# A change to a kernel

A Trainium2 kernel in Tile. Each change is traced through the code before it is run; then its result is given, and at the end why.

## The inputs

From the reference program:

~~~python
D_MODEL = 2048
BATCH = 1
SEQ = 256
DEPTH = 1
HEAD_DIM = 64
N_MIXERS = 4
GROUP_WIDTH = D_MODEL // N_MIXERS
N_HEADS = GROUP_WIDTH // HEAD_DIM
NSA_KV_HEADS = 2
NSA_GQA = N_HEADS // NSA_KV_HEADS
CMP_LEN = 32
CMP_STRIDE = 16
SLC_LEN = 64
SLC_TOP = 16
WINDOW = 512
FORCE_BONUS = 1.0e3
N_BUCKETS = 32
MAX_DISTANCE = 1024
CONV_W = 3
CHUNK = 128
Q_BLOCK = 128
D_FF = -(-8 * D_MODEL // (3 * 256)) * 256
NEG_INF = -1.0e30
A_Q_COLS = N_HEADS * HEAD_DIM
A_KV_COLS = 6 * NSA_KV_HEADS * HEAD_DIM
A_GATE_COLS = 3 * N_HEADS
B_COLS = 3 * GROUP_WIDTH
C_COLS = 2 * GROUP_WIDTH
D_COLS = 3 * GROUP_WIDTH
SPLIT_POINTS = (A_Q_COLS, A_Q_COLS + A_KV_COLS, A_Q_COLS + A_KV_COLS + A_GATE_COLS, A_Q_COLS + A_KV_COLS + A_GATE_COLS + B_COLS, A_Q_COLS + A_KV_COLS + A_GATE_COLS + B_COLS + C_COLS)
W_IN_COLS = SPLIT_POINTS[-1] + D_COLS
CHUNK_2 = 64
D_PLE = 256
EPS = 1e-6
POOL_WIDTH = D_MODEL // 2
POOL_WINDOWS = (2, 4, 8, 16)
POOL_GROUPS = len(POOL_WINDOWS)
def setup_inputs(seed=0):
    out = dict(first_inputs(seed))
    for name, value in second_inputs(seed + 1).items():
        if name != "x":
            out[name + "_2"] = value
    return out
def setup_inputs(seed=0):
    import zlib
    import numpy as np
    out = dict(_drawn_inputs(seed))
    spreads = {}
    factors = {'q_gain': 3.347,
     'k_gain': 3.217,
     'mix_norm_gain_2': 3.833,
     'q_lat_gain_2': 8.0,
     'kv_lat_gain_2': 7.998,
     'q_norm_gain_2': 8.0,
     'k_norm_gain_2': 8.0,
     'ffn_norm_gain_2': 17.016,
     'ple_norm_gain_2': 64.0}
    for name, (base, spread) in spreads.items():
        noise = np.random.default_rng([zlib.crc32(name.encode()), seed]).standard_normal(out[name].shape)
        drawn = base * np.exp(spread * noise) if base else spread * noise
        out[name] = __import__('jax').numpy.asarray(drawn.astype(out[name].dtype))
    for name, factor in factors.items():
        out[name] = (out[name] * factor).astype(out[name].dtype)
    return out
~~~

## The kernel

This version passes the check below. Parts that the changes do not touch are left out, as marked.

~~~python
import numpy as np
import concourse.bass as bass
import concourse.tile as tile
from concourse import mybir
F32 = mybir.dt.float32
F32R = mybir.dt.float32r
BF = mybir.dt.bfloat16
I32 = mybir.dt.int32
U32 = mybir.dt.uint32
AF = mybir.ActivationFunctionType
OP = mybir.AluOpType
AX = mybir.AxisListType
T = 256
D = 2048
DFF = 5632
NEG = -1.0e30
CH = 1024
GORD = [3, 2, 1, 0]
HORD = [0, 4, 1, 5, 2, 6, 3, 7]
def blocks(w):
    k, c = w.shape
    b = w.reshape(k // 128, 128, c // 128, 128).transpose(2, 0, 1, 3).reshape(-1, 8, 128, 128)
    return np.ascontiguousarray(b.transpose(0, 2, 1, 3)).reshape(-1, 128, CH)
def rows(w, n):
    k, c = w.shape
    return np.ascontiguousarray(w.reshape(k // (128 * n), n, 128, c).transpose(0, 2, 1, 3)).reshape(-1, 128, n * c)
def cols(v):
    return v.reshape(-1, 128).T
COLS = {}
CONST = {}
def rel_bucket_np(n):
    import math
    n = np.maximum(n, 0)
    nf = np.maximum(n, 1).astype(np.float32)
    large = 16 + (np.log(nf / np.float32(16)) / np.float32(math.log(64)) * np.float32(16)).astype(np.int32)
    return np.where(n < 16, n, np.minimum(large, 31))
def layout(i):
# ... lines 38 to 65 left out
    kr = w2[:, 2048:]
    a["w_lat"] = blocks(np.concatenate([w2[:, 1536:2048], w2[:, 1024:1536], kr, kr], axis=1))
    grp = lambda w: np.concatenate([w[..., g * 256:g * 256 + 256] for g in GORD], axis=-1)
    a["w_pc"] = blocks(grp(w2[:, :1024]))
    wp = i["w_pool_2"][0][GORD]
    a["w_pool"] = np.ascontiguousarray(wp.reshape(4, 2, 128, 2, 128).transpose(0, 3, 1, 2, 4).reshape(2, 8, 128, 128)
                                       .transpose(0, 2, 1, 3)).reshape(2, 128, CH)
    uq = i["w_uq_2"][0].reshape(512, 8, 192)
    a["w_uq"] = blocks(np.concatenate([uq[:, :, :128].reshape(512, 1024), uq[:, :, 128:].reshape(512, 512)], axis=1))
    ukv = i["w_ukv_2"][0].reshape(512, 8, 256)
    a["w_uk"] = blocks(np.ascontiguousarray(ukv[:, :, :128]).reshape(512, 1024))
    uv = np.ascontiguousarray(ukv[:, :, 128:]).reshape(512, 2, 512)
    a["w_uv"] = np.concatenate([rows(uv[:, j], 2) for j in range(2)], axis=0)
    wo2 = i["w_out_2"][0]
    a["w_o2a"] = blocks(grp(wo2[:1024].T).T)
# ... lines 81 to 116 left out
    for m in range(128):
        e = m % 64
        if e < 32:
            rot[m + 32, m] = -1.0
        else:
            rot[m - 32, m] = 1.0
    inv = (10000.0 ** (-np.arange(0, 64, 2) / 64.0)).astype(f)
    t = np.arange(T)
    inv16 = np.stack([1.0 / np.minimum(np.arange(16) + 1, wd) for wd in (2, 4, 8, 16)]).astype(f)
    keep = {
        "ident": np.eye(128, dtype=f),
        "iota": np.tile(r.astype(f), (128, 1)),
        "sel2": (r[:, None] // 64 == np.arange(2)[None, :]).astype(f),
        "one": np.ones((128, 1), f),
        "invf": np.tile(inv, 4)[:, None],
        "inv16": np.tile(inv16.reshape(1, 64), (128, 1)),
# ... lines 133 to 155 left out
    a["past"] = np.tile(np.where(dist < 0, f(NEG), f(0.0)).astype(f), (8, 1))
    a["cmaskb"] = np.concatenate([(r < 64).astype(f)[None, :], np.where(r >= 64, f(NEG), f(0.0)).astype(f)[None, :]], axis=1)
    return a
class Lanes:
    def __init__(self, n):
        self.lanes = [[] for _ in range(n)]
    def add(self, lane, gen):
        self.lanes[lane].append(gen)
    def step(self):
        for lane in self.lanes:
            while lane:
                try:
                    next(lane[0])
                    break
                except StopIteration:
                    lane.pop(0)
    def finish(self, which=None):
        while any(self.lanes if which is None else [self.lanes[j] for j in which]):
            self.step()
def program(tc, A, out, stage=99, dbg=None):
    nc = tc.nc
    import contextlib
    es = contextlib.ExitStack()
    pool = lambda name, bufs, **k: es.enter_context(tc.tile_pool(name=name, bufs=bufs, **k))
    const = pool("const", 1)
    big = pool("big", 10)
    rawp = pool("rawp", 4)
    hip = pool("hip", 3)
    lop = pool("lop", 3)
    accp = pool("accp", 4, space=bass.MemoryType.PSUM)
    bgA = pool("bgA", 2, space=bass.MemoryType.PSUM)
    bgO = pool("bgO", 1, space=bass.MemoryType.PSUM)
    bgN = pool("bgN", 1, space=bass.MemoryType.PSUM)
    dram = pool("scratch", 1, space=bass.MemoryType.DRAM)
    es.enter_context(tc.manual_schedule())
    V, S, G, PE, SP = nc.vector, nc.scalar, nc.gpsimd, nc.tensor, nc.sync
    def slab(name, dt=F32):
        return big.tile([128, 4096], dt, name=name, tag="big")
    class Carve:
        def __init__(self, name, dt=F32):
            self.t, self.n = slab(name, dt), 0
        def __call__(self, *shape, p=128):
            n = int(np.prod(shape))
            assert self.n + n <= 4096, (self.n, shape)
            v = self.t[:p, self.n:self.n + n]
            self.n += n
            if len(shape) > 1:
                names = "abcd"[:len(shape)]
                v = v.rearrange("p (%s) -> p %s" % (" ".join(names), " ".join(names)),
                                **{k: s for k, s in zip(names, shape)})
            return v
    def bank(p, name):
        return p.tile([128, 512], F32, name=name, tag="bank")
    order = []
    def add(name, first=0, last=None, F=CH):
        ap = A[name]
        for j in range(first, ap.shape[0] if last is None else last):
            order.append((ap[j], ap.shape[2]))
    def add_kout(name, nk, half):
        ap = A[name]
        for j in range(nk):
            order.append((ap[j * 128:(j + 1) * 128, half * CH:(half + 1) * CH], CH))
    add("w_aq"); add("w_av"); add("w_av1"); add("w_dqk"); add("w_dv"); add("w_cu"); add("w_cv"); add("w_b")
    add("w_out1"); add("w_out2")
    if stage > 1:
        add("w_gu")
        add_kout("w_down", 44, 0); add_kout("w_down", 44, 1)
    if stage > 2:
        add("w_lat"); add("w_uk"); add("w_uv"); add("w_pc", 0, 4); add("w_uq"); add("w_pc", 4); add("w_pool")
        add("w_o2a"); add("w_o2b")
    if stage > 3:
        add("w_pq"); add("w_u")
        add_kout("w_v", 128, 0); add_kout("w_v", 128, 1)
    if stage > 4:
        add("w_pp"); add("w_pg")
    st = dict(dma=0, split=0, cur=-1, blk=8)
    raw, hi, lo = {}, {}, {}
    def dma_one(part=1):
        j = int(st["dma"])
        if j < len(order):
            src, F = order[j]
            a, b = int(st["dma"] % 1 * F), int((st["dma"] % 1 + part) * F)
            if a == 0:
                raw[j] = rawp.tile([128, CH], F32, name="raw", tag="raw")
            SP.dma_start(raw[j][:, a:b], src[:, a:b])
            st["dma"] += part
    def split_one(part=1):
        j = int(st["split"])
        if j < len(order):
            F = order[j][1]
            a, b = int(st["split"] % 1 * F), int((st["split"] % 1 + part) * F)
            if a == 0:
                hi[j] = hip.tile([128, CH], F32R, name="whi", tag="whi")
                lo[j] = lop.tile([128, CH], F32R, name="wlo", tag="wlo")
            S.copy(hi[j][:, a:b], raw[j][:, a:b])
            V.tensor_sub(lo[j][:, a:b], raw[j][:, a:b], hi[j][:, a:b].bitcast(F32))
            st["split"] += part
            if b == F:
                del raw[j]
                dma_one()
    lanes = Lanes(5)
    flags = {}
    def until(name):
        while not flags.get(name):
            lanes.step()
    def next_chunk():
        if st["cur"] >= 0:
            del hi[st["cur"]], lo[st["cur"]]
            lanes.step()
        st["cur"] += 1
        while st["split"] <= st["cur"] + 2 and st["split"] < len(order):
            split_one()
        st["blk"] = 0
        return hi[st["cur"]], lo[st["cur"]]
    def next_block():
        if st["blk"] == 8:
            next_chunk()
        j = st["blk"]
        st["blk"] += 1
        c = st["cur"]
        return hi[c][:, j * 128:(j + 1) * 128], lo[c][:, j * 128:(j + 1) * 128]
    def mm3(ps, wh, wl, xh, xl, start, stop, **k):
        PE.matmul(ps, wh, xh, start=start, stop=False, **k)
        PE.matmul(ps, wh, xl, start=False, stop=False, **k)
        PE.matmul(ps, wl, xh, start=False, stop=stop, **k)
    def project(n, kb, x, done, k0=0, lag=0, ready=None):
        xh, xl = x
        pend = []
        for j in range(n):
            ps = bank(accp, "acc")
            for k in range(kb):
                wh, wl = next_block()
                mm3(ps[:, :T], wh, wl, xh[:, k0 + k], xl[:, k0 + k], k == 0, k == kb - 1)
            pend.append((j, ps))
            while pend and (ready is None or ready() or len(pend) > 3):
                if ready is not None and not ready():
                    while not ready():
                        lanes.step()
                jj, pp = pend.pop(0)
                done(jj, pp[:, :T])
        while pend:
            while ready is not None and not ready():
                lanes.step()
            jj, pp = pend.pop(0)
            done(jj, pp[:, :T])
    def project_t(widths, n_cols, x, done):
        xh, xl = x
        ps = [bank(accp, "acc") for _ in range(2)]
        nk = sum(widths)
        k = 0
        for w in widths:
            wh, wl = next_chunk()
            for j in range(w):
                h, l = wh[:, j * n_cols:(j + 1) * n_cols], wl[:, j * n_cols:(j + 1) * n_cols]
                for tt in range(2):
                    s = slice(tt * 128, tt * 128 + 128)
                    o = ps[tt][:, :n_cols]
                    PE.matmul(o, xh[:, k, s], h, start=k == 0, stop=False)
                    PE.matmul(o, xl[:, k, s], h, start=False, stop=False)
                    PE.matmul(o, xh[:, k, s], l, start=False, stop=k == nk - 1)
                k += 1
        st["blk"] = 8
        for tt in range(2):
            done(tt, ps[tt][:, :n_cols])
    def k_outer(nk, act, evac, first=None):
        parts = dict(first or {})
        seq = [(h, k) for h in range(2) for k in range(nk)]
        for n in range(2):
            if n not in parts:
                parts[n] = act(*seq[n])
        for n, (half, k) in enumerate(seq):
# ... lines 327 to 331 left out
            for j in range(8):
                wh, wl = next_block()
                o = ps[j // 2][:, (j % 2) * T:(j % 2) * T + T]
                PE.matmul(o, wh, ah, start=(k == 0 and j % 2 == 0), stop=False, skip_group_check=True)
                PE.matmul(o, wh, al, start=False, stop=False, skip_group_check=True)
                PE.matmul(o, wl, ah, start=False, stop=(k == nk - 1), skip_group_check=True)
# ... lines 338 to 340 left out
    keep = const.tile([128, nkeep], F32, name="keep")
    colt = const.tile([128, A["cols"].shape[1]], F32, name="colt")
    K = lambda n: keep[:, CONST[n][0]:CONST[n][0] + CONST[n][1]]
    C = lambda n, j=None: colt[:, COLS[n][0]:COLS[n][0] + COLS[n][1]] if j is None else \
        colt[:, COLS[n][0] + j:COLS[n][0] + j + 1]
    ident, iota, sel2, one = K("ident"), K("iota"), K("sel2"), K("one")
    rtok = const.tile([128, 2, 2], F32, name="rtok")
    rb = const.tile([128, T], F32, name="rb")
    sm = const.tile([128, 4, 64], F32, name="sm")
    acc_sq = const.tile([128, T], F32, name="acc_sq")
    sq = const.tile([128, 2, T], F32, name="sq")
    def rsqrt(v, y, z):
        G.tensor_scalar(y.bitcast(I32), v.bitcast(I32), -0.5, float(0x5f3759df), op0=OP.mult, op1=OP.add)
        for _ in range(3):
            G.tensor_mul(z, y, y)
            G.tensor_mul(z, z, v)
            G.tensor_scalar(z, z, -0.5, 1.5, op0=OP.mult, op1=OP.add)
            G.tensor_mul(y, y, z)
    def spread(dst, col):
        PE.transpose(dst, col.to_broadcast([128, 128]), ident)
    def x_norm(name, delay=0):
        flags[name] = False
        for _ in range(delay):
            yield
        p = bank(bgN, "pn")
        for tt in range(2):
            PE.matmul(p[:, tt:tt + 1], acc_sq[:, tt * 128:tt * 128 + 128], one, start=True, stop=True)
# ... lines 368 to 373 left out
        yield
        p = bank(bgN, "pn")
        for tt in range(2):
            spread(p[:, tt * 128:tt * 128 + 128], rtok[:, tt, 0:1])
        S.copy(rb, p[:, :T])
        flags[name] = True
        yield
    def part(h, l, src, gain):
        if gain is None:
            S.copy(h, src)
            (G if flags.get("gates") else V).tensor_sub(l, src, h.bitcast(F32))
        else:
            S.activation(h, src, AF.Identity, scale=gain)
            V.scalar_tensor_tensor(l, src, gain, h.bitcast(F32), op0=OP.mult, op1=OP.subtract)
    def x_block(j, x, gain, xh, xl, squares=True):
        part(xh[:, j], xl[:, j], x[:, j], gain[:, j:j + 1])
        if squares:
            x_square(j, x[:, j])
    def x_square(j, b, acc=acc_sq):
        s = sq[:, j % 2]
        if j == 0:
            S.activation(acc, b, AF.Square)
        else:
            S.activation(s, b, AF.Square)
            G.tensor_add(acc, acc, s)
    def residual(gain, xh, xl):
        def done(j, ps):
            V.tensor_add(x[:, j], x[:, j], ps)
            if j:
                x_block(j - 1, x, gain, xh, xl)
        return done
    def view3(t, n=16):
        return t[:, :n * T].rearrange("p (k t) -> p k t", t=T)
    def par(t):
        return view3(t[0]), view3(t[1])
    x = view3(slab("x"))
    xh, xl = view3(slab("xh", F32R)), view3(slab("xl", F32R))
    X = (xh, xl)
    x2 = view3(slab("x2"))
    G.memset(sm, 0.0)
    S.activation(sm[:, 3, 0:1], sm[:, 3, 0:1], AF.Square)
    p = bank(bgN, "pn")
    for _ in range(40):
        PE.matmul(p[:, :128], sm[:, 0, 0:1].bitcast(BF)[:, 0:1].to_broadcast([128, 128]), sm[:, 0:1].bitcast(BF)[:, 0, :128],
# ... lines 418 to 420 left out
    for n, (a, b) in enumerate(loads):
        SP.dma_start(x[:, a:b], A["xt"][:, a:b])
        dma_one(0.5 if n < 2 else 1)
    SP.dma_start(keep, A["keep"])
    for n, (a, b) in enumerate(loads):
        for j in range(a, b):
            x_block(j, x, C("norm_mix"), xh, xl, False)
        if n != 3:
            split_one(0.5 if n < 2 else 1)
    for j in range(0, 16, 4):
        G.tensor_mul(x2[:, j:j + 4], x[:, j:j + 4], x[:, j:j + 4])
    def x2_sum():
        for _ in range(3):
            yield
        for n in (8, 4, 2):
            V.tensor_add(x2[:, 0:n], x2[:, 0:n], x2[:, n:2 * n])
            if n == 8:
                yield
        V.tensor_add(acc_sq, x2[:, 0], x2[:, 1])
        yield
    lanes.add(0, x2_sum())
    lanes.add(0, x_norm("n1", 0))
    cA = Carve("cA")
    q, ksw, kcv, vsw = cA(4, T), cA(2, T), cA(2, T), cA(2, T)
    oa = q
    cM = Carve("cM")
    mixc = cM(A["mixc"].shape[1])
    M = lambda n: mixc[:, CONST[n][0]:CONST[n][0] + CONST[n][1]]
# ... lines 449 to 469 left out
    def bias_gen():
# ... lines 471 to 478 left out
        for _ in range(3):
# ... lines 480 to 483 left out
        scr = dram.tile([8, 512], F32, name="scr")
        G.dma_start(scr, bv)
        G.dma_start(gw, bass.AP(tensor=scr.tensor, offset=scr.offset, ap=[[1, 128], [512, 8], [1, 384]]))
        for _ in range(4):
# ... lines 488 to 493 left out
        for tt in range(2):
            p = bank(bgA, "pa")
            a0 = 159 - 128 * tt
            pv = p[:, :120].rearrange("p (h n) -> p h n", n=15)
# ... lines 498 to 502 left out
    def w1_gen():
        while not flags.get("n1"):
            yield
        G.dma_start(w1.rearrange("p i a e -> p (i a e)"), A["cmp1"])
        G.dma_start(w2.rearrange("p i d -> p (i d)"), A["cmp2"])
        G.tensor_copy(zb[:, :, :, 32:34], C("cpos").rearrange("p (i a h) -> p i a h", i=2, a=8))
        yield
    lanes.add(1, bias_gen())
    lanes.add(3, w1_gen())
    def pairs(fn, dst, tag, acc):
        banks = []
        def po(b):
            if not banks:
                banks.append(bank(bgO, "po"))
            return banks[0][:, b % 2 * T:b % 2 * T + T]
        def lane(j):
            for b in range(4):
                yield from fn(j, b, lambda b=b: po(b))
                n = flags[(tag, b)] = flags.get((tag, b), 0) + 1
                if n == 2:
                    S.copy(dst[:, b], po(b))
                    x_square(b, po(b), acc)
                    flags[(tag, "done", b)] = True
                while b and not flags.get((tag, "done", b - 1)):
                    yield
        return lane
    def group_norm(o, gain, h, l, c, wait=None, name=None, acc=None):
        while wait is not None and not flags.get(wait):
            yield
        if acc is None:
            acc = c[:, 0]
            for j in range(2):
# ... lines 535 to 538 left out
        yield
        p = bank(bgN, "pn")
        for tt in range(2):
            PE.matmul(p[:, tt:tt + 1], acc[:, tt * 128:tt * 128 + 128], one, start=True, stop=True)
# ... lines 543 to 546 left out
        yield
        p = bank(bgN, "pn")
        for tt in range(2):
            spread(p[:, tt * 128:tt * 128 + 128], sm[:, 1, 2 + tt:3 + tt])
# ... lines 551 to 558 left out
        flags[name] = True
        yield
    def a_done(j, ps):
        if j < 4:
            S.activation(sq6[:, j], ps, AF.Square)
            V.tensor_scalar(q[:, j], ps, C("q_gain"), 0.125, op0=OP.mult, op1=OP.mult)
        elif j < 6:
            S.activation(sq6[:, j], ps, AF.Square)
            V.tensor_scalar(ksw[:, j - 4], ps, C("k_gain"), None, op0=OP.mult)
        else:
            V.tensor_mul(kcv[:, j - 6], ps, rb)
    project(8, 16, X, a_done, ready=lambda: flags.get("n1"))
    def cmp_keys():
        for h in range(2):
            for g in range(2):
                G.dma_start(zz[64 * h:64 * h + 64, :, g, 0:T - h], kcv[64 * g:64 * g + 64, :, h:T])
        for _ in range(3):
# ... lines 576 to 579 left out
        yield
        p = bank(bgN, "pn")
        for i in range(2):
            for a in range(8):
                PE.matmul(p[:, 34 * i:34 * i + 34], w1[:, i, a], zb[:, i, a], start=a == 0, stop=a == 7)
        S.copy(zs, p[:, :68].rearrange("p (i n) -> p i n", i=2))
        yield
        p = bank(bgN, "pn")
        for i in range(2):
            o = p[:64, 32 * i:32 * i + 31]
# ... lines 590 to 600 left out
        yield
        p = bank(bgN, "pn")
        for g in range(2):
            PE.matmul(p[64 * g:64 * g + 64, :15], w2[:, 0], h1[:, 0, g, :15], start=True, stop=True)
# ... lines 605 to 609 left out
        yield
        p = bank(bgN, "pn")
        PE.matmul(p[:15, :2], ksq[:, :15], sel2, start=True, stop=True)
        v, y, t = sm[:15, 0, 36:38], sm[:15, 1, 36:38], sm[:15, 2, 36:38]
# ... lines 614 to 617 left out
        yield
        p = bank(bgN, "pn")
        PE.transpose(p[:, :15], widec[:15], ident[:15, :15])
        V.tensor_mul(kc[:, :15], kc[:, :15], p[:, :15])
# ... lines 622 to 624 left out
    def qk_norm():
        p = bank(bgN, "pn")
        for tt in range(2):
            for j in range(6):
# ... lines 629 to 640 left out
        for i in range(2):
# ... lines 642 to 644 left out
            yield
            p = bank(bgN, "pn")
            for tt in range(2):
                PE.transpose(p[:, tt * 128:tt * 128 + 128], wide[:, tt], ident)
# ... lines 649 to 652 left out
    def av_done(tt, ps):
        S.activation(vsw[:, tt], ps[:, :256], AF.Identity, scale=rtok[:, tt, 0:1])
        e = sm[:, 3, tt * 24:tt * 24 + 24]
        V.tensor_scalar(e, ps[:, 256:280], rtok[:, tt, 0:1], None, op0=OP.mult)
        S.activation(e, e, AF.Exp, scale=-1.0)
        V.tensor_scalar(e, e, 1.0, None, op0=OP.add)
        V.reciprocal(gate[:, tt], e)
        flags["av"] = tt == 1
    project_t([3] * 5 + [1], 280, X, av_done)
    def cmp_probs():
        while not (flags.get("kc") and flags.get("av")):
            yield
        for j in range(2):
            p = bank(bgA, "pa")
            r = slice(64 * j, 64 * j + 64)
            for tt in range(2):
# ... lines 669 to 673 left out
        P = pc[:, :, :, :15]
# ... lines 675 to 677 left out
        V.tensor_reduce(m, P, axis=AX.X, op=OP.max)
        V.tensor_sub(P, P, m[:, :, :, None].to_broadcast([128, 2, 8, 15]))
        S.activation(P, P, AF.Exp)
        yield
        V.tensor_reduce(s, P, axis=AX.X, op=OP.add)
        V.reciprocal(s, s)
        V.tensor_mul(s, s, gate[:, :, 0:24:3])
        G.tensor_mul(P, P, M("cmask").rearrange("p (t h n) -> p t h n", t=2, h=8)[:, :, :, :15])
        G.tensor_mul(P, P, s[:, :, :, None].to_broadcast([128, 2, 8, 15]))
        yield
        flags["cmp"] = True
    nt = {}
    def nsa(j, b, po):
        while not (flags.get("qk") and flags.get("av")):
            yield
        if "c" not in nt:
            nt["c"] = Carve("nsat")
        if j not in nt:
            c = nt["c"]
            nt[j] = (c(2, T), c(5, 128), c(4, 2))
        s_, pt_, ss = nt[j]
        h = 2 * b + j
        r = slice(64 * j, 64 * j + 64)
        for tt in range(2):
            ns = 128 * (tt + 1)
            u0 = 128 if tt == 0 else 0
            p = bank(bgA, "pa")
            pv = p.rearrange("p (b s) -> p b s", b=2)[:, :, :ns]
            PE.matmul(pv, q[r, b, tt * 128:tt * 128 + 128], ksw[r, :, :ns], start=True, stop=True)
            sv = s_[:, :, :ns]
            V.scalar_tensor_tensor(sv, pv, rq[:, tt, h:h + 1], bias[:, h:h + 1, u0:u0 + ns].to_broadcast([128, 2, ns]),
                                   op0=OP.mult, op1=OP.add)
            V.tensor_reduce(ss[:, 0], sv, axis=AX.X, op=OP.max)
            G.tensor_scalar(ss[:, 1], ss[:, 0], -1.0, None, op0=OP.mult)
            yield
            for i in range(2):
                S.activation(sv[:, i], sv[:, i], AF.Exp, bias=ss[:, 1, i:i + 1], accum_out=ss[:, 2, i:i + 1])
            yield
            V.reciprocal(ss[:, 3], ss[:, 2])
            V.tensor_mul(ss[:, 3], ss[:, 3], gate[:, tt, h * 3 + 1:h * 3 + 3])
            for i in range(2):
                V.tensor_scalar(sv[:, i], sv[:, i], ss[:, 3, i:i + 1], None, op0=OP.mult)
            yield
            p = bank(bgA, "pa")
            for i in range(2):
                for k in range(tt + 1):
                    PE.transpose(p[:, (i * (tt + 1) + k) * 128:(i * (tt + 1) + k) * 128 + 128],
                                 s_[:, i, k * 128:k * 128 + 128], ident)
            nn = 2 * (tt + 1)
            S.copy(pt_[:, :nn], p[:, :nn * 128].rearrange("p (a t) -> p a t", t=128))
            if not flags.get("cmp"):
                while not flags.get("cmp"):
                    yield
                for _ in range(3 * j):
                    yield
            p = bank(bgA, "pa")
            PE.transpose(p[:15, :128], pc[:, tt, h, :15], ident)
            V.tensor_copy(pt_[:15, 4], p[:15, :128])
            yield
            o = po()[r, tt * 128:tt * 128 + 128]
            PE.matmul(o, vc[:15, 64 * j:64 * j + 64], pt_[:15, 4], start=True, stop=False)
            for i in range(2):
                for k in range(tt + 1):
                    PE.matmul(o, vsw[:, k, i * 128 + j * 64:i * 128 + j * 64 + 64], pt_[:, i * (tt + 1) + k],
                              start=False, stop=(i == 1 and k == tt))
            if tt == 0:
                yield
# ... lines 745 to 747 left out
    lanes.add(2, lnsa(1))
    cD = Carve("cD")
    dq, dk, dv = cD(4, T), cD(4, T), cD(2, 512)
    od = dq
    ob = cD(4, T)
    def d_done(j, ps):
        if j < 4:
            V.scalar_tensor_tensor(dq[:, j], ps, 0.125, rb, op0=OP.mult, op1=OP.mult)
        else:
            V.tensor_mul(dk[:, j - 4], ps, rb)
    project(8, 16, X, d_done)
    def dv_done(tt, ps):
        S.activation(dv[:, tt], ps, AF.Identity, scale=rtok[:, tt, 0:1])
    project_t([2] * 8, 512, X, dv_done)
    cS = {}
    def stick(j, b, po):
        while not flags.get(("a", "done", 3)):
            yield
        if "c" not in cS:
            cS["c"] = Carve("cS")
        if j not in cS:
            c = cS["c"]
            cS[j] = (c(384), c(384), c(384))
        t1, t2, t3 = cS[j]
        h = 2 * b + j
        r = slice(64 * j, 64 * j + 64)
        pz = bank(bgA, "pa")
        PE.matmul(pz[:, 0:256], dk[r, b, 0:128], dq[r, b, :], start=True, stop=False)
        PE.matmul(pz[:, 0:128], identb, futb, start=False, stop=True)
# ... lines 777 to 785 left out
        V.scalar_tensor_tensor(t2, z, 0.0, t1, op0=OP.max, op1=OP.add)
        V.scalar_tensor_tensor(t3, z, 0.0, t1, op0=OP.min, op1=OP.subtract)
        yield
        yield
        pt = bank(bgA, "pa")
        PE.matmul(pt[:, 0:256], M("tri"), t2[:, 0:256], start=True, stop=False)
        PE.matmul(pt[:, 128:256], M("ones"), t2[:, 256:384], start=False, stop=True)
# ... lines 793 to 801 left out
    lanes.add(2, ldone(1))
    cC = Carve("cC")
    u, vt, oc, wt = cC(4, T), cC(2, 512), cC(4, T), cC(8, 128)
    G.dma_start(wt.rearrange("p h q -> p (h q)"), A["sguw"])
# ... lines 806 to 809 left out
    def u_done(j, ps):
        V.tensor_mul(u[:, j], ps, rb)
        S.activation(u[:, j], u[:, j], AF.Gelu_apprx_tanh)
    project(4, 16, X, u_done)
    def cv_done(tt, ps):
        S.activation(vt[:, tt], ps, AF.Gelu_apprx_tanh, scale=rtok[:, tt, 0:1], accum_out=ln[:, tt:tt + 1])
    project_t([2] * 8, 512, X, cv_done)
    def sgu():
        mu, va, y, z = ln[:, 0:2], ln[:, 2:4], ln[:, 4:6], ln[:, 6:8]
# ... lines 819 to 827 left out
        for b in range(4):
            p = bank(bgN, "pn")
            for j in range(2):
                for tt in range(2):
# ... lines 832 to 838 left out
            yield
    m1 = slab("m1", F32R).rearrange("p (s k t) -> p s k t", s=2, t=T)
    lanes.add(0, sgu())
    lanes.add(0, group_norm(oc, C("gg_c"), m1[:, 0, 4:8], m1[:, 1, 4:8], gtmp))
    lanes.add(0, group_norm(oa, C("gg_a"), m1[:, 0, 0:4], m1[:, 1, 0:4], gtmp, ("a", "done", 3), "ga", acc_sq))
    G.memset(zp[:, :, 0:2], 0.0)
    def b_done(j, ps):
# ... lines 846 to 850 left out
        elif k == 1:
            V.tensor_mul(bg[:, i], ps, rb)
            G.tensor_mul(zp[:, i, 2:], bg[:, i], cg[:, i])
            S.activation(cg[:, i], zp[:, i, 2:], AF.Identity, scale=w(2))
        else:
            V.tensor_mul(bg[:, i], ps, rb)
            V.scalar_tensor_tensor(cg[:, i], zp[:, i, 1:257], w(1), cg[:, i], op0=OP.mult, op1=OP.add)
# ... lines 858 to 860 left out
    until("ga")
    m2 = slab("m2", F32R).rearrange("p (s k t) -> p s k t", s=2, t=T)
    lanes.add(0, group_norm(ob, C("gg_b"), m2[:, 0, 0:4], m2[:, 1, 0:4], gtmp))
    lanes.add(0, group_norm(od, C("gg_d"), m2[:, 0, 4:8], m2[:, 1, 4:8], gtmp, ("d", "done", 3), "gd", acc_d))
    def o1_done(j, ps):
        V.tensor_add(x[:, j], x[:, j], ps)
    project(16, 8, (m1[:, 0], m1[:, 1]), o1_done)
    until("gd")
    xh, xl = view3(slab("xh", F32R)), view3(slab("xl", F32R))
    project(16, 8, (m2[:, 0], m2[:, 1]), residual(C("norm_ffn"), xh, xl))
    x_block(15, x, C("norm_ffn"), xh, xl)
# ... lines 872 to 876 left out
    lanes.add(0, x_norm("n2", 3))
    cL = Carve("cL")
    lat = cL(8, T)
    ltmp = cL(4, T)
    kr = cL(T)
    cs_ = cL(2, T)
    krr = cL(T)
    def rope_tables():
        while not flags.get("n2"):
            yield
        posi = lat[:, 0].bitcast(I32)
        G.dma_start(posi, bass.AP(tensor=A["pos"].tensor, offset=A["pos"].offset, ap=[[0, 128], [1, T]]))
# ... lines 889 to 893 left out
        def parts(v):
            c1 = float(np.float32(np.floor(v * 2.0 ** 11 / 2.0 ** np.ceil(np.log2(v))) / 2.0 ** 11 * 2.0 ** np.ceil(np.log2(v))))
            r1 = v - c1
            c2 = float(np.float32(np.floor(r1 * 2.0 ** 11 / 2.0 ** np.ceil(np.log2(r1))) / 2.0 ** 11 * 2.0 ** np.ceil(np.log2(r1))))
            return c1, c2, float(np.float32(v - c1 - c2))
# ... lines 899 to 922 left out
        flags["rope"] = True
    hT = [view3(slab("hT")) for _ in range(3)]
    hblk = lambda j: hT[j // 16][:, j % 16]
    cF = Carve("cF")
    fg, fu = cF(2, T), cF(2, T)
    def gu_done(j, ps):
        f, k = divmod(j, 2)
        i = f % 2
        if k == 0:
            V.tensor_mul(fg[:, i], ps, rb)
            S.activation(fg[:, i], fg[:, i], AF.Silu)
        else:
            V.tensor_mul(fu[:, i], ps, rb)
            G.tensor_mul(hblk(f), fg[:, i], fu[:, i])
    lanes.add(3, rope_tables())
    ring = slab("ring", F32R).rearrange("p (n s t) -> p n s t", s=2, t=T)
    def act_of(src):
        cnt = [0]
        def act(half, k):
            j = cnt[0] % 8
            cnt[0] += 1
            part(ring[:, j, 0], ring[:, j, 1], src(half, k), None)
            return ring[:, j, 0], ring[:, j, 1]
        return act
    act = act_of(lambda half, k: hblk(k))
    first = {}
    def gu_done2(j, ps):
        gu_done(j, ps)
        if j in (83, 85):
            n = (j - 83) // 2
            first[n] = act(0, n)
    project(88, 16, (xh, xl), gu_done2, ready=lambda: flags.get("n2"))
    xh, xl = view3(slab("xh", F32R)), view3(slab("xl", F32R))
    def blocks_gen(js, x, gain, xh, xl):
        for j in js:
            x_block(j, x, gain, xh, xl)
            if j % 2:
                yield
    def down_evac(half, ps):
        for i, q_ in enumerate(ps):
            j = half * 8 + 2 * i
            V.tensor_add(x[:, j:j + 2], x[:, j:j + 2], q_)
        g = blocks_gen(range(half * 8, half * 8 + 8), x, C("mix2"), xh, xl)
        if half == 0:
            lanes.add(0, g)
        else:
            for _ in g:
                pass
# ... lines 971 to 975 left out
    lanes.add(0, x_norm("n3", 3))
    cN = Carve("cN")
    qn, kn = cN(8, T), cN(8, T)
    cV = Carve("cV")
    vm, qr = cV(2, 1024), cV(4, T)
    rot = cV(128)
# ... lines 982 to 988 left out
    G.tensor_copy(cmb, cm)
    lp = slab("lp", F32R).rearrange("p (w s k t) -> p w s k t", w=2, s=2, t=T)
    def lat_done(j, ps):
        if j == 8:
            V.tensor_mul(kr, ps, rb)
            return
        V.tensor_mul(lat[:, j], ps, rb)
        if j == 3:
            lanes.add(0, group_norm(lat[:, 0:4], C("kvlat"), lp[:, 1, 0], lp[:, 1, 1], ltmp, None, "kv"))
        if j == 7:
            lanes.add(0, group_norm(lat[:, 4:8], C("qlat"), lp[:, 0, 0], lp[:, 0, 1], ltmp, None, "ql"))
    project(9, 16, (xh, xl), lat_done, ready=lambda: flags.get("n3"))
    cP = slab("cP")
    xp = cP[:, :4 * 272].rearrange("p (k t) -> p k t", t=272)
    pa = cP[:, 4 * 272:6 * 272].rearrange("p (k t) -> p k t", t=272)
    pb = cP[:, 6 * 272:8 * 272].rearrange("p (k t) -> p k t", t=272)
    pd = cP[:, 8 * 272:8 * 272 + 512].rearrange("p (k t) -> p k t", t=T)
    sq2 = cP[:, 8 * 272 + 512:8 * 272 + 1536].rearrange("p (k t) -> p k t", t=T)
    G.memset(xp[:, :, 0:16], 0.0)
    dl = slab("dl", F32R).rearrange("p (s k t) -> p s k t", s=2, t=T)
    def window(n):
        g = GORD[n]
        w = 2 << g
        i = (n % 2) * 2
        src = xp[:, i:i + 2]
        cur, o, step = src, 0, 1
        bufs = [pa, pb]
        for lv in range(g + 1):
            nxt = bufs[lv % 2]
            m = 272 - (2 * step - 1)
            G.tensor_add(nxt[:, :, 2 * step - 1:], cur[:, :, 2 * step - 1:], cur[:, :, step - 1:272 - step])
            cur = nxt
            step *= 2
            yield
        if g:
            yield
        x0 = src[:, :, 16:]
        V.scalar_tensor_tensor(pd, cur[:, :, 16:], 1.0 / w, x0, op0=OP.mult, op1=OP.subtract)
        iv = K("inv16")[:, 16 * g:16 * g + 16][:, None, :].to_broadcast([128, 2, 16])
        t = other = bufs[(g + 1) % 2][:, :, 16:32]
        G.tensor_mul(t, cur[:, :, 16:32], iv)
        G.tensor_sub(pd[:, :, 0:16], t, x0[:, :, 0:16])
        yield
        S.copy(dl[:, 0, 2 * n:2 * n + 2], pd)
        if g:
            yield
        V.tensor_sub(dl[:, 1, 2 * n:2 * n + 2], pd, dl[:, 0, 2 * n:2 * n + 2].bitcast(F32))
        flags["win"] = n
    def pc_done(base):
        def f(j, ps):
            j += base
            V.tensor_mul(xp[:, j % 4, 16:], ps, rb)
            if j % 2:
                lanes.add(4, window(j // 2))
        return f
    def ss_mm(dst, s, rhs):
        for tt in range(2):
            PE.matmul(dst[:, tt], s[:, tt * 128:tt * 128 + 128], rhs, start=True, stop=True)
    pend_ss = []
    def uq_done(j, ps):
        s = sq2[:, j % 4]
        S.activation(s, ps, AF.Square)
        if j < 8:
            V.tensor_scalar(qn[:, j], ps, C("qn"), float(192 ** -0.5), op0=OP.mult, op1=OP.mult)
        else:
            V.tensor_scalar(qr[:, j - 8], ps, C("qr"), float(192 ** -0.5), op0=OP.mult, op1=OP.mult)
        pend_ss.append((s, 0 if j < 8 else 1, j if j < 8 else j - 8))
        if len(pend_ss) > 2:
            ss_one()
    pss = bank(bgO, "po")
    pssv = pss[:, :48].rearrange("p (k t n) -> p k t n", k=3, t=2)
    def ss_one():
        s, kind, j = pend_ss.pop(0)
        if kind == 1:
            ss_mm(pssv[:, 1, :, 2 * j:2 * j + 2], s, sel2)
        else:
            ss_mm(pssv[:, kind, :, j:j + 1], s, one)
    def rope(t, gained):
        p = bank(bgN, "pn")
        PE.matmul(p[:, :T], rot, t, start=True, stop=True)
        V.tensor_mul(rtmp, p[:, :T], cs_[:, 1])
        G.tensor_mul(t, t, cs_[:, 0])
        G.tensor_add(t, t, rtmp)
    def uk_done(j, ps):
        s = sq2[:, j % 4]
        S.activation(s, ps, AF.Square)
        V.tensor_scalar(kn[:, j], ps, C("kn"), None, op0=OP.mult)
        pend_ss.append((s, 2, j))
        if len(pend_ss) > 2:
            ss_one()
    def kr_gen():
        while not flags.get("ql"):
            yield
        s = lat[:64, 0]
        S.activation(s, kr[:64], AF.Square)
        V.tensor_scalar(krr, kr, C("kr"), None, op0=OP.mult)
        yield
        for tt in range(2):
            PE.matmul(pss[:, 48 + tt:49 + tt], s[:, tt * 128:tt * 128 + 128], one[:64], start=True, stop=True)
        while not flags.get("rope"):
            yield
        rope(krr, None)
        yield
    def uv_done(c):
        def f(tt, ps):
            S.copy(vm[:, tt, c * 512:c * 512 + 512], ps)
        return f
    until("kv")
    project(8, 4, (lp[:, 1, 0], lp[:, 1, 1]), uk_done)
    lanes.add(0, kr_gen())
    for c in range(2):
        project_t([2, 2], 512, (lp[:, 1, 0], lp[:, 1, 1]), uv_done(c))
    project(2, 16, (xh, xl), pc_done(0))
    until("ql")
    project(12, 4, (lp[:, 0, 0], lp[:, 0, 1]), uq_done)
    while pend_ss:
        ss_one()
    lanes.finish([0])
    def q_gen():
        V.tensor_copy(ssq, pssv)
        V.tensor_copy(sskr, pss[:, 48:50])
        q_, k_ = ssq[:, 0], ssq[:, 2]
        G.tensor_add(q_, q_, ssq[:, 1])
        for tt in range(2):
            G.tensor_scalar(ssq[:, 1, tt], k_[:, tt], sskr[:, tt:tt + 1], None, op0=OP.add)
        a = ssq[:, 0:2].rearrange("p a b c -> p (a b c)")
        G.tensor_scalar(a, a, 1.0 / 192, 1e-6, op0=OP.mult, op1=OP.add)
        rsqrt(a, rkq.rearrange("p a b c -> p (a b c)"), sm[:, 2, 0:32])
        yield
        for j in range(4):
            rope(qr[:, j], None)
            yield
            flags[("qr", j)] = True
    lanes.add(0, q_gen())
    mt = {}
    def mla(lane, h):
        b, j = divmod(h, 2)
        while not flags.get(("qr", b)):
            yield
        if "c" not in mt:
            mt["c"] = Carve("mlat")
        if lane not in mt:
            c = mt["c"]
            mt[lane] = (c(384), c(3, 128), c(T), c(4, 2))
        s_, pt_, rbs, ss = mt[lane]
        rq_, rk_ = rkq[:, 0], rkq[:, 1]
        r = slice(64 * j, 64 * j + 64)
        p = bank(bgN, "pn")
        for tt in range(2):
            spread(p[:, tt * 128:tt * 128 + 128], rk_[:, tt, h:h + 1])
        S.copy(rbs, p[:, :T])
        yield
        p = bank(bgA, "pa")
        for tt in range(2):
            ns = 128 * (tt + 1)
            o = p[:, tt * 128:tt * 128 + ns]
            t = slice(tt * 128, tt * 128 + 128)
            PE.matmul(o, qn[:, h, t], kn[:, h, :ns], start=True, stop=False)
            PE.matmul(o, qr[r, b, t], krr[r, :ns], start=False, stop=False)
            PE.matmul(p[:, tt * 128 + ns - 128:tt * 128 + ns], cmb[:, :128], cmb[:, 128:], start=False, stop=True)
        V.tensor_mul(s_[:, 0:128], p[:, 0:128], rbs[:, 0:128])
        V.tensor_mul(s_[:, 128:384], p[:, 128:384], rbs)
        for tt in range(2):
            sv = s_[:, tt * 128:tt * 128 + 128 * (tt + 1)]
            V.tensor_reduce(ss[:, 0, tt:tt + 1], sv, axis=AX.X, op=OP.max)
        G.tensor_mul(ss[:, 1], ss[:, 0], rq_[:, :, h])
        G.tensor_scalar(ss[:, 1], ss[:, 1], -1.0, None, op0=OP.mult)
        yield
        for tt in range(2):
            sv = s_[:, tt * 128:tt * 128 + 128 * (tt + 1)]
            S.activation(sv, sv, AF.Exp, scale=rq_[:, tt, h:h + 1], bias=ss[:, 1, tt:tt + 1], accum_out=ss[:, 2, tt:tt + 1])
        yield
        V.reciprocal(ss[:, 3], ss[:, 2])
        for tt in range(2):
            sv = s_[:, tt * 128:tt * 128 + 128 * (tt + 1)]
            V.tensor_scalar(sv, sv, ss[:, 3, tt:tt + 1], None, op0=OP.mult)
        yield
        p = bank(bgA, "pa")
        for k in range(3):
            PE.transpose(p[:, k * 128:k * 128 + 128], s_[:, k * 128:k * 128 + 128], ident)
        S.copy(pt_, p[:, :384].rearrange("p (a t) -> p a t", t=128))
        yield
        o = bank(bgO, "po")
        PE.matmul(o[:, 0:128], vm[:, 0, h * 128:h * 128 + 128], pt_[:, 0], start=True, stop=True)
        for k in range(2):
            PE.matmul(o[:, 128:256], vm[:, k, h * 128:h * 128 + 128], pt_[:, 1 + k], start=k == 0, stop=k == 1)
        part(m3[:, 0, h], m3[:, 1, h], o[:, :T], None)
        yield
    def mla_lane(lane):
        for _ in range(2 * lane):
            yield
        for h in range(lane, 8, 3):
            yield from mla(lane, h)
        flags[("mla", lane)] = True
    m3 = slab("m3", F32R).rearrange("p (s k t) -> p s k t", s=2, t=T)
    for j in range(3):
        lanes.add(j + 1, mla_lane(j))
    project(6, 16, (xh, xl), pc_done(2))
    m2 = slab("m2", F32R).rearrange("p (s k t) -> p s k t", s=2, t=T)
    def pool_done(j, ps):
        part(m2[:, 0, j], m2[:, 1, j], ps, C("pool_scale", j))
    for g in range(4):
        while flags.get("win", -1) < g:
            lanes.step()
        project(2, 2, (dl[:, 0, 2 * g:2 * g + 2], dl[:, 1, 2 * g:2 * g + 2]), lambda j, ps, g=g: pool_done(2 * g + j, ps))
    def oo_done(j, ps):
        V.tensor_add(x[:, j], x[:, j], ps)
    project(16, 8, (m2[:, 0], m2[:, 1]), oo_done)
    for j in range(3):
        until(("mla", j))
    xh, xl = view3(slab("xh", F32R)), view3(slab("xl", F32R))
    project(16, 8, (m3[:, 0], m3[:, 1]), residual(C("ffn2"), xh, xl))
    x_block(15, x, C("ffn2"), xh, xl)
    if stage == 3:
        SP.dma_start(out["x"], x)
        es.close()
        return
    lanes.add(0, x_norm("n4", 3))
    xs = dram.tile([128, 16, T], F32, name="xs")
    G.dma_start(xs, x)
    cK = Carve("cK")
    subk, qring, eg = cK(8, 2, 128), cK(2, T), cK(2, 3, 128)
    G.dma_start(subk.rearrange("p h s n -> p (h s n)"), A["subk"])
    sc = slab("sc").rearrange("p (t h s n) -> p t h s n", t=2, h=8, s=2)
    cT = Carve("cT")
    xt_ = cT(2, T)
    cand, oh = cT(2, 16, 16), cT(2, 2, 16, 16)
    vv, ii, iif = cT(2, 2, 16), cT(2, 2, 16).bitcast(U32), cT(2, 2, 16)
    vs, ci, cf, c1, gs = cT(2, 16), cT(2, 16).bitcast(U32), cT(2, 16), cT(2, 2, 16), cT(2, 4)
    e1T, e2T, gT = sq[:, 0], sq[:, 1], acc_sq
    yh, yl = view3(slab("yh", F32R)), view3(slab("yl", F32R))
    def renorm():
        while not flags.get("n4"):
            yield
        for j in range(16):
            t = xt_[:, j % 2]
            V.tensor_mul(t, x[:, j], rb)
            part(yh[:, j], yl[:, j], t, C("ffn2", j))
            yield
        flags["y"] = True
    lanes.add(1, renorm())
    def pq_done(j, ps):
        h, s = divmod(j, 2)
        qv = qring[:, s]
        V.tensor_mul(qv, ps, rb)
        pend_sc.append((h, s))
        if len(pend_sc) > 1:
            score()
    pend_sc = []
    def score():
        h, s = pend_sc.pop(0)
        p = bank(bgA, "pa")
        for tt in range(2):
            PE.matmul(p[:, tt * 128:tt * 128 + 128], qring[:, s, tt * 128:tt * 128 + 128], subk[:, h, s], start=True, stop=True)
        S.copy(sc[:, :, h, s], p[:, :256].rearrange("p (t n) -> p t n", t=2))
        flags[("sc", h)] = flags.get(("sc", h), 0) + 1
    LOW = -3.0e38
    def top16(items):
# ... lines 1247 to 1260 left out
    def topk():
        for h in range(8):
            while flags.get(("sc", h), 0) < 2:
                yield
            both = [(tt, s) for tt in range(2) for s in range(2)]
# ... lines 1266 to 1297 left out
        for tt in range(2):
            p = bank(bgN, "pn")
            for k in range(3):
                PE.transpose(p[:, k * 128:k * 128 + 128], eg[:, tt, k], ident)
# ... lines 1302 to 1305 left out
    lanes.add(2, topk())
    project(16, 16, (xh, xl), pq_done, ready=lambda: flags.get("n4"))
    while pend_sc:
        score()
    until("y")
    act_s = {}
    QACT = (1, 4, 6)
    def gates(half):
        while not (flags.get("topk") and flags.get(("u", half))):
            yield
        c = Carve("gq%d" % half)
        Q, P = c(2, 8, 64).bitcast(BF), c(2, 8, 96).bitcast(BF)
        iob, gp, gd = c(64).bitcast(BF), c(T, 2).bitcast(BF)[:, :, 0:3], c(2, T)
# ... lines 1319 to 1328 left out
        def slots(i, t0, ks):
            for k in ks:
                t = t0 + k
                q_ = Q[:, i, k]
                if k in QACT:
                    S.activation(q_, iob, AF.Abs, bias=ne2[:, t:t + 1])
                    S.activation(q_, q_, AF.Relu, scale=-1.0, bias=one)
                else:
                    G.tensor_scalar(q_, iob, e2T[:, t:t + 1], None, op0=OP.is_equal)
                V.scalar_tensor_tensor(P[:, i, k].rearrange("p (g n) -> p g n", g=3),
                                       iob[:, i0:i0 + 64][:, None, :].to_broadcast([128, 3, 64]), e1T[:, t:t + 1],
                                       gp[:, t][:, :, None].to_broadcast([128, 3, 64]), op0=OP.is_equal, op1=OP.mult)
        def products(i):
            p = bank(bgA, "pa")
            for k in range(8):
                for g in range(3):
                    PE.matmul(p[:, k * 64:k * 64 + 64], Q[:, i, k], P[:, i, k, g * 64:g * 64 + 64], start=g == 0, stop=g == 2)
            return p
        def apply(p, t0):
            pv = p.rearrange("p (t i) -> p i t", t=8)
            for a in range(4):
                v = act_s[half * 4 + a][:, :, t0:t0 + 8]
                V.tensor_mul(v, v, pv[:, 16 * a:16 * a + 16])
# ... lines 1352 to 1368 left out
    def u_act(j, ps):
        if j % 16 == 0:
            act_s[j // 16] = view3(slab("A%d" % (j // 16)))
        S.activation(act_s[j // 16][:, j % 16], ps, AF.Gelu_apprx_tanh)
        if j % 64 == 63:
            flags[("u", j // 64)] = True
    project(128, 16, (yh, yl), u_act)
    ring = slab("ring", F32R).rearrange("p (n s t) -> p n s t", s=2, t=T)
    xb = {}
    def load_x():
        if "x" not in xb:
            xb["x"] = view3(slab("x"))
            G.dma_start(xb["x"], xs)
    def a_src(half, k):
# ... lines 1383 to 1386 left out
        if (half, k) == (1, 40):
            xb["h"], xb["l"] = view3(slab("xh", F32R)), view3(slab("xl", F32R))
            lanes.add(0, blocks_gen(range(8), xb["x"], C("ple"), xb["h"], xb["l"]))
        if (half, k) == (1, 90):
            cE = xb["c"] = Carve("cE")
            pf = cE(2, T)
            G.dma_start(pf, A["pt"])
            pl = xb["p"] = slab("pl", F32R).rearrange("p (s k t) -> p s k t", s=2, t=T)
            lanes.add(0, p_parts(pf, pl))
        return act_s[k // 16][:, k % 16]
    def p_parts(pf, pl):
        yield
        yield
        for k in range(2):
            part(pl[:, 0, k], pl[:, 1, k], pf[:, k], None)
            yield
        flags["pl"] = True
    def v_evac(half, ps):
        x_ = xb["x"]
        for i, q_ in enumerate(ps):
            j = half * 8 + 2 * i
            V.tensor_add(x_[:, j:j + 2], x_[:, j:j + 2], q_)
        if half:
            lanes.add(0, blocks_gen(range(8, 16), x_, C("ple"), xb["h"], xb["l"]))
# ... lines 1411 to 1421 left out
    def pp_done(j, ps):
        S.copy(pp[:, j], ps)
    project(16, 2, (pl[:, 0], pl[:, 1]), pp_done)
    def g_done(j, ps):
        t = gt5[:, j % 4]
        V.tensor_mul(t, ps, rb)
        S.activation(t, t, AF.Sigmoid)
        V.tensor_mul(t, t, pp[:, j])
        V.tensor_add(t, t, x[:, j])
        SP.dma_start(out["x"][:, j], t)
# ... lines 1432 to 1434 left out
def kernel(**inputs):
    import concourse.bacc as bacc
    from concourse.bass_utils import run_bass_kernel_spmd
    arrays = layout(inputs)
    nc = bacc.Bacc("TRN2", target_bir_lowering=False, num_devices=1)
    A = {n: nc.dram_tensor(n, a.shape, mybir.dt.from_np(a.dtype), kind="ExternalInput").ap() for n, a in arrays.items()}
    o = nc.dram_tensor("out", (128, 16, T), F32, kind="ExternalOutput").ap()
    with tile.TileContext(nc) as tc:
        program(tc, A, {"x": o})
    r = run_bass_kernel_spmd(nc, [arrays], core_ids=[0])
    y = r.results[0]["out"]
    return np.ascontiguousarray(y.transpose(2, 1, 0)).reshape(1, T, D)
~~~

## The check

Each version is built for the chip and then run in the instruction-level simulator with its race detector on. The run must end, and the outputs must be finite and agree with the reference within bounds. A version can fail by a data race, a semaphore race, a deadlock, NaN or inf, wrong values, a read of memory that it has not written, or a refusal by the build. The simulator fills memory that was never written with NaN and refuses most reads of bytes that still belong to an earlier tile. Tile gives a tile its slot at its first write; tiles of one tag take their slots in the order in which the code first writes them, while other ready work may be reordered; a deadlock over slots is found when the kernel is built. The race detector takes semaphore waits and drains, with what follows from them, as order. Queue order serves between TensorE's matmuls and transposes, except in the row-tile case below; on another engine it does not order a compute instruction's write after an earlier compute instruction's read, whatever the distance. It also counts as data races, when nothing orders them, two engines on one PSUM bank and 32-partition quadrant, reads included; two matmuls from different row tiles of one tiling mode into one bank and quadrant; and two Pool instructions in which different Q7 cores both read or both write the same 16 partitions, the cores being counted from each operand's start partition. A wait on an engine's compute instruction covers its earlier compute instructions. Most reads of SBUF or PSUM bytes last written under another tensor's name are refused, padding included.

## Change 1, to the kernel above

~~~diff
--- before.py
+++ after.py
@@ -221,7 +221,7 @@
         add("w_gu")
         add_kout("w_down", 44, 0); add_kout("w_down", 44, 1)
     if stage > 2:
-        add("w_lat"); add("w_uk"); add("w_uv"); add("w_pc", 0, 4); add("w_uq"); add("w_pc", 4); add("w_pool")
+        add("w_lat"); add("w_uk"); add("w_uv", 0, 2); add("w_pc", 0, 4); add("w_uq"); add("w_pc", 4); add("w_uv", 2); add("w_pool")
         add("w_o2a"); add("w_o2b")
     if stage > 3:
         add("w_pq"); add("w_u")
@@ -1064,7 +1064,7 @@
         else:
             ss_mm(pssv[:, kind, :, j:j + 1], s, one)
     def rope(t, gained):
-        p = bank(bgN, "pn")
+        p = bank(bgA, "pa")
         PE.matmul(p[:, :T], rot, t, start=True, stop=True)
         V.tensor_mul(rtmp, p[:, :T], cs_[:, 1])
         G.tensor_mul(t, t, cs_[:, 0])
@@ -1096,8 +1096,7 @@
     until("kv")
     project(8, 4, (lp[:, 1, 0], lp[:, 1, 1]), uk_done)
     lanes.add(0, kr_gen())
-    for c in range(2):
-        project_t([2, 2], 512, (lp[:, 1, 0], lp[:, 1, 1]), uv_done(c))
+    project_t([2, 2], 512, (lp[:, 1, 0], lp[:, 1, 1]), uv_done(0))
     project(2, 16, (xh, xl), pc_done(0))
     until("ql")
     project(12, 4, (lp[:, 0, 0], lp[:, 0, 1]), uq_done)
@@ -1168,6 +1167,8 @@
             PE.transpose(p[:, k * 128:k * 128 + 128], s_[:, k * 128:k * 128 + 128], ident)
         S.copy(pt_, p[:, :384].rearrange("p (a t) -> p a t", t=128))
         yield
+        while h >= 4 and not flags.get("uv"):
+            yield
         o = bank(bgO, "po")
         PE.matmul(o[:, 0:128], vm[:, 0, h * 128:h * 128 + 128], pt_[:, 0], start=True, stop=True)
         for k in range(2):
@@ -1184,6 +1185,8 @@
     for j in range(3):
         lanes.add(j + 1, mla_lane(j))
     project(6, 16, (xh, xl), pc_done(2))
+    project_t([2, 2], 512, (lp[:, 1, 0], lp[:, 1, 1]), uv_done(1))
+    flags["uv"] = True
     m2 = slab("m2", F32R).rearrange("p (s k t) -> p s k t", s=2, t=T)
     def pool_done(j, ps):
         part(m2[:, 0, j], m2[:, 1, j], ps, C("pool_scale", j))
~~~

### Trace

1. Hunks in order.
   - Weight order: `w_uv` chunks 2.. move from before `w_pc` to after it, ahead of `w_pool`.
   - `rope`: its PSUM bank moves from `bgN` (1 slot) to `bgA` (2 slots).
   - The loop over `c` shrinks to `uv_done(0)`.
   - `mla` spins on `flags["uv"]` for `h >= 4` before its `bgO` bank.
   - `uv_done(1)` now runs after `pc_done(2)`. It reads `lp` (tag "big"), uses two `accp` banks and writes `vm[:, :, 512:1024]`; then the flag is set.

2. Does the weight stream still match its consumers? `rows(uv[:, j], 2)` on 512 rows gives 2 chunks per j, so chunks 0 and 1 are j=0, and 2 and 3 are j=1. Consumption: lat 9*16=144 blocks = 18 chunks, uk 32 = 4, uv(0) 2, pc(0) 32 = 4, uq 48 = 6, pc(2) 96 = 12, uv(1) 2, pool 4*2*2=16 blocks = 2. The new `order` lists exactly these. `project_t` starts with `next_chunk()` after 96 blocks, a whole number of chunks, and sets `st["blk"] = 8`. This place matches.

3. `rope` bank: a full-bank tile with one start/stop matmul, read by `V.tensor_mul(rtmp, p[:, :T], ...)` at once. No generator holds a `bgA` tile across a yield in `mla`: each `p` there is evacuated before the next yield. No slot problem is visible. Two engines do not meet on a bank unordered, since Tile tracks the tile.

4. Who writes `vm` columns 512.. before heads 4 to 7 read them? `S.copy(vm[:, tt, 512:1024], ps)` is traced before `flags["uv"] = True`, and the spin sits before the matmuls on `vm`. Lane 1 (heads 1, 4, 7) spins holding only its own `pt_`, with no `po` bank. `until(("mla", j))` steps the lanes later, so the spin ends. Head 3 reads columns 384:512, which uv(0) wrote.

5. `lp` now lives longer: how many "big" slots are held? `big = pool("big", 10)`. During `project(6, 16, (xh, xl), pc_done(2))` the live slabs are:
   - `x` (read by `oo_done`), `xh`, `xl`;
   - `cN` (`qn`, `kn`), `cV` (`vm`, `qr`), `cL` (`krr`, `cs_`);
   - `cP` (`xp`), `dl` (read by the pool projections).
   That is 8. `lp` formerly ended with `project(12, 4, (lp[:, 0, 0], ...))`, so `mlat` and `m3` made exactly 10. With uv(1) after pc(2), `lp` is the 9th, `mlat` the 10th and `m3` the 11th.

6. Is `m3` first written while all ten are held? Each of pc(2)'s 12 chunks makes one `lanes.step()`. Step 1: `q_gen` runs to its first yield. Step 2: rope of `qr[:, 0]`. Step 3: the flag for b=0 is set, and lane 1's head 0 does its spread. Step 4 scores, step 5 exp, step 6 reciprocal, step 7 transposes and `S.copy(pt_, ...)`, step 8 `part(m3[:, 0, 0], m3[:, 1, 0], ...)`. Step 8 falls at the start of pc(2)'s 8th chunk; chunks 8 to 12 still read `xh` and `xl`, and `lp` is read after them.

7. Can a slot be freed while that first write waits? The write is `S.copy(h, src)` on ScalarE. In the same `next_chunk`, after `lanes.step()`, comes `split_one`, whose `S.copy(hi[j]...)` is also on ScalarE. Splits reach two chunks ahead, so chunk 10's split stands behind the `m3` copy. PE's matmuls on chunk 10 need that split; the last reads of `xh` and `xl` are in chunk 12; the reads of `lp` come after. The other holders (`cN`, `cV`, `cL`, `mlat`, `cP`, `dl`, `x`) are needed by later heads, windows or projections.

8. Could reordering dissolve the cycle? By data alone the split does not depend on `m3`, so a scheduler that lifted it over the blocked copy would free `xh`. The program enters `tc.manual_schedule()`, which points to each queue keeping the written order; the Trainium skill gives ScalarE as strict FIFO. On the written order the copy waits for a slot, the slot for PE, and PE for a copy behind the waiting one.

9. Remaining places: `uv_done(1)` takes two of four `accp` banks after pc(2) has evacuated its own. `m2` is first written after uv(1), when `xh`, `xl` and `lp` are finished. Engine and memory are legal for every moved operand. Lines of `group_norm` and `k_outer` are left out and do not bear on the count.

10. Weighing: stream order, `vm` coverage and banks hold. The one fault is the eleventh live slab: the first write of `m3` waits for a slot that only work queued behind it can release. The forecast is a slot deadlock found at build; the residual doubt is how far manual scheduling lets ready work overtake.

Verdict before the run: it deadlocks (chance of passing: 17 in 100).

### Result

The version deadlocked.

~~~text
DeadlockException: Deadlock detected!
Tile po_14772 (needed by I-14773, InstMatmult from kernel.py::1173) is waiting for a slot of tag 'bank' of pool 'bgO' (bufs=1); all of that tag's slots are held by po_14766.
Tile m3_14430 (needed by I-14770, InstTensorCopy from kernel.py::383) is waiting for a slot of tag 'big' of pool 'big' (bufs=10); all of that tag's slots are held by cL_4687, cN_13185, cP_13813, cV_13186, dl_13815, lp_13190, mlat_14525, x_93, xh_10292, xl_10293.
Tile raw_14785 (needed by I-14786, InstDMACopy from kernel.py::240) is waiting for a slot of tag 'raw' (without tag= or offset=, a tile's tag is its name) of pool 'rawp' (bufs=4); all of that tag's slots are held by raw_14599, raw_14645, raw_14695, raw_14740.
If the tiles on a line above must be live at the same time, raise bufs= for their tag or give some of them another tag.
  line 1445, in kernel: with tile.TileContext(nc) as tc:
~~~

## Trying a fix

Steps 5 to 8 found it: line 383's `S.copy` first writes `m3_14430`, the eleventh slab, while `lp_13190` is among the ten holders of `big` (bufs=10). The `po` and `raw` lines follow. The last `lp` read must be written before that copy, still inside the head lanes' window.

~~~diff
--- before.py
+++ after.py
@@ -222,5 +222,5 @@
         add_kout("w_down", 44, 0); add_kout("w_down", 44, 1)
     if stage > 2:
-        add("w_lat"); add("w_uk"); add("w_uv", 0, 2); add("w_pc", 0, 4); add("w_uq"); add("w_pc", 4); add("w_uv", 2); add("w_pool")
+        add("w_lat"); add("w_uk"); add("w_uv", 0, 2); add("w_pc", 0, 4); add("w_uq"); add("w_pc", 4, 8); add("w_uv", 2); add("w_pc", 8); add("w_pool")
         add("w_o2a"); add("w_o2b")
     if stage > 3:
@@ -1185,7 +1185,8 @@
     for j in range(3):
         lanes.add(j + 1, mla_lane(j))
-    project(6, 16, (xh, xl), pc_done(2))
+    project(2, 16, (xh, xl), pc_done(2))
     project_t([2, 2], 512, (lp[:, 1, 0], lp[:, 1, 1]), uv_done(1))
     flags["uv"] = True
+    project(4, 16, (xh, xl), pc_done(4))
     m2 = slab("m2", F32R).rearrange("p (s k t) -> p s k t", s=2, t=T)
     def pool_done(j, ps):
~~~

The split projection takes 4 `w_pc` chunks, 2 `w_uv` chunks, then 8 `w_pc` chunks, matching the new order. `lp` is last read in chunk 6, and `m3` is first written at step 8, so ten slots suffice. Windows keep or gain steps before `xp` is overwritten, and `uv` is set before head 4. The remaining risk is a release stuck behind queued work, which seems small because chunk 6's splits precede the `m3` copy. Chance of passing: 88 in 100.

The patched version passed the check.

The pass confirms that `lp` can free its slot before `m3` is first written; the patched version was not run on a chip. It cures the fault and gives up part of the delay: `uv_done(1)` now precedes eight `w_pc` chunks, and the `uv` spin no longer has to wait. "must be written before that copy" is too strong: `mlat`'s 3096 columns could instead take the 3328 of `lat`, `ltmp` and `kr`, whose printed uses are finished by then. It rests on left-out lines, such as those that place `rtmp`.

## Why change 1 failed

The deciding rule comes from the check's text: Tile gives a tile its slot at its first write, and a deadlock over slots is found when the kernel is built. Before the change, the last reads of `lp` stood in `project(12, 4, (lp[:, 0, 0], lp[:, 0, 1]), uq_done)`, ahead of the head lanes, so `m3` could take the tenth slot.

On a chip. The build stops while the instructions are being ordered, so no program exists and nothing reaches a chip.

The trace in hindsight. The forecast was right, and by the right cause. Steps 5 to 7 decided it and hold.

Step 8 is incomplete. In written order head 1's matmul into `po`, I-14773 in the message, stands on TensorE ahead of the eighth chunk's matmuls. It waits for head 0's evacuation, so lifting the split alone would not have freed `xh`.

Step 8 also rested on a guess, that `tc.manual_schedule()` keeps written order. The result settles only that ready work did not overtake far enough to free a slot. The patched version's pass shows no second fault in what it shares with the change, and the left-out lines named in step 9 did not matter.

To carry over. When a change moves a tile's last read later in a kernel with a full slot pool, list every tile of that tag live at each first write between the read's old place and its new one. Here `mlat` still found the tenth slot, and `m3` did not. Where the slots are all held, check whether at least one can be released without work queued behind that write.
